# A change to a kernel

A Trainium2 kernel in raw Bass. Each change is traced through the code before it is run; then its result is given, and at the end why.

## The inputs

From the reference program:

~~~python
D_MODEL = 1024
BATCH = 1
SEQ = 256
DEPTH = 2
DEC_BATCH = 8
DEC_SEQ = 8
PAST_LEN = 2048
PAGE_SIZE = 128
MIX_WIDTH = D_MODEL
SGU_HEADS = 4
SGU_WIDTH = MIX_WIDTH // 2
SGU_HEAD_DIM = SGU_WIDTH // SGU_HEADS
CHUNK = 128
POOL_WINDOWS = (2, 4, 8, 16)
POOL_GROUPS = len(POOL_WINDOWS)
POOL_WIDTH = MIX_WIDTH - SGU_WIDTH
POOL_GROUP_DIM = POOL_WIDTH // POOL_GROUPS
POOL_BUF = max(POOL_WINDOWS) - 1
IN_WIDTH = 2 * SGU_WIDTH + POOL_WIDTH
D_FF = 7 * D_MODEL // 2
N_EXPERTS = 8
TOP_K = 2
N_DENSE = (DEPTH + 1) // 2
N_MOE = DEPTH // 2
EPS = 1e-6
kernel_name = 'hybrid_sgu_pool_adaln_decoder_step'
_drawn_inputs = setup_inputs
def setup_inputs(seed: int = 0) -> dict:
    key = jax.random.key(seed)
    ks = jax.random.split(key, 32)
    f32 = jnp.float32
    nrm = lambda k, shape, s: jax.random.normal(k, shape, f32) * s
    gain = lambda k, shape: 1.0 + nrm(k, shape, 0.02)
    return {
        'x_prompt': nrm(ks[0], (BATCH, SEQ, D_MODEL), 1.0),
        'x_sample': nrm(ks[1], (DEC_BATCH, DEC_SEQ, D_MODEL), 1.0),
        'state_pool': nrm(ks[2], (DEPTH, DEC_BATCH, POOL_BUF, POOL_WIDTH), 1.0),
        'c_prompt': nrm(ks[3], (BATCH, D_MODEL), 1.0),
        'c_sample': nrm(ks[4], (DEC_BATCH, D_MODEL), 1.0),
        'norm1_g': gain(ks[5], (DEPTH, D_MODEL)),
        'norm2_g': gain(ks[6], (DEPTH, D_MODEL)),
        'ada_w': nrm(ks[7], (DEPTH, D_MODEL, 6 * D_MODEL), 0.5 * D_MODEL ** -0.5),
        'ada_b': nrm(ks[8], (DEPTH, 6 * D_MODEL), 0.02),
        'w_in': nrm(ks[9], (DEPTH, D_MODEL, IN_WIDTH), D_MODEL ** -0.5),
        'v_norm_g': gain(ks[10], (DEPTH, SGU_WIDTH)),
        'v_norm_b': nrm(ks[11], (DEPTH, SGU_WIDTH), 0.02),
        'sgu_w': nrm(ks[12], (DEPTH, SGU_HEADS, CHUNK, CHUNK), CHUNK ** -0.5),
        'sgu_b': 1.0 + nrm(ks[13], (DEPTH, SGU_HEADS, CHUNK), 0.1),
        'pool_w': nrm(ks[14], (DEPTH, POOL_GROUPS, POOL_GROUP_DIM, POOL_GROUP_DIM), POOL_GROUP_DIM ** -0.5),
        'pool_scale': 1.0 + nrm(ks[15], (DEPTH, POOL_WIDTH), 0.1),
        'branch_a_g': gain(ks[16], (DEPTH, SGU_WIDTH)),
        'branch_b_g': gain(ks[17], (DEPTH, POOL_WIDTH)),
        'w_out': nrm(ks[18], (DEPTH, MIX_WIDTH, D_MODEL), MIX_WIDTH ** -0.5),
        'ffn_w1': nrm(ks[19], (N_DENSE, D_MODEL, D_FF), D_MODEL ** -0.5),
        'ffn_w3': nrm(ks[20], (N_DENSE, D_MODEL, D_FF), D_MODEL ** -0.5),
        'ffn_w2': nrm(ks[21], (N_DENSE, D_FF, D_MODEL), D_FF ** -0.5),
        'router_w': nrm(ks[22], (N_MOE, D_MODEL, N_EXPERTS), D_MODEL ** -0.5),
        'moe_w1': nrm(ks[23], (N_MOE, N_EXPERTS, D_MODEL, D_FF), D_MODEL ** -0.5),
        'moe_w3': nrm(ks[24], (N_MOE, N_EXPERTS, D_MODEL, D_FF), D_MODEL ** -0.5),
        'moe_w2': nrm(ks[25], (N_MOE, N_EXPERTS, D_FF, D_MODEL), D_FF ** -0.5),
        'final_g': gain(ks[26], (D_MODEL,)),
    }
def setup_inputs(seed=0):
    import zlib
    import numpy as np
    out = dict(_drawn_inputs(seed))
    spreads = {}
    factors = {'norm2_g': 3.449,
     'v_norm_g': 2.907,
     'v_norm_b': 2.82,
     'branch_a_g': 6.145,
     'branch_b_g': 6.316,
     'final_g': 2.777}
    for name, (base, spread) in spreads.items():
        noise = np.random.default_rng([zlib.crc32(name.encode()), seed]).standard_normal(out[name].shape)
        drawn = base * np.exp(spread * noise) if base else spread * noise
        out[name] = __import__('jax').numpy.asarray(drawn.astype(out[name].dtype))
    for name, factor in factors.items():
        out[name] = (out[name] * factor).astype(out[name].dtype)
    return out
~~~

## The kernel

This version passes the check below. Parts that the changes do not touch are left out, as marked.

~~~python
from contextlib import ExitStack
import numpy as np
import concourse.bass as bass
import concourse.mybir as mybir
F32 = mybir.dt.float32
F32R = mybir.dt.float32r
I32 = mybir.dt.int32
U32 = mybir.dt.uint32
ALU = mybir.AluOpType
ACT = mybir.ActivationFunctionType
AX = mybir.AxisListType
P = 128
D = 1024
KD = D // P
DEPTH = 2
NP_TOK = 256
NSEQ = 8
TS = 8
NS_TOK = NSEQ * TS
T = NP_TOK + NS_TOK
VBLK = (0, P, T - P)
BLK = [P, P, NS_TOK]
NBLK = len(BLK)
ROWS = 1 + NSEQ
NMOD = 6 * KD
QROWS = 32
H = 4
HALF = 512
BUF = 15
WIN = (2, 4, 8, 16)
BIAS_ROW = 96
PADP = 16
DFF = 3584
B = 512
KB = B // P
NSTEP = DFF // B
E = 8
EPS = 1e-6
NV = 84
R_N1, R_N2, R_ADAB, R_PS, R_AG, R_BG, R_FG = 0, 8, 16, 64, 68, 72, 76
RAW = 6
SPL = 3
EXTRA_MAX = 4
NI = E + EXTRA_MAX
AHEAD = 2
N_IN, N_OUT, N_FFN = 6, 4, 6 * NSTEP
FIRST_MOD = [(0, c) for c in range(4)]
IN_MOD = [[(l, c) for c in range(4, 10)] for l in range(DEPTH)]
GATE_MOD = [[(l, 10), (l, 11)] for l in range(DEPTH)]
NEXT_MOD = [(1, c) for c in range(4)]
def mixer_parts(l):
    parts = []
    for j in range(N_IN):
        parts += [("in", l, 1), ("ada", IN_MOD[l][j:j + 1])]
    parts += [("out", l, 3), ("ada", GATE_MOD[l])]
    return parts
PARTS = ([("ada", FIRST_MOD)] + mixer_parts(0) + [("ada", NEXT_MOD[0:1]), ("out", 0, 1), ("ada", NEXT_MOD[1:]),
         ("ffn", 0, N_FFN)] + mixer_parts(1) + [("out", 1, 1)])
KIND = []
BLOCK = {}
START, START_S = {}, {}
n_plain = n_split = 0
for part in PARTS:
    if part[0] == "ada":
        for key in part[1]:
            BLOCK[key] = n_plain // 2
            KIND += [(True, n_plain), (True, n_plain + 1)]
            n_plain += 2
    else:
        START.setdefault(part[0:2], len(KIND))
        START_S.setdefault(part[0:2], n_split)
        for _ in range(part[2]):
            KIND.append((False, n_split))
            n_split += 1
ROW_BANK = {n: 6 + n % 2 for n in range(n_plain // 2)}
FOLD_BANK = {n: 5 for n in range(n_plain // 2)}
# ... lines 77 to 82 left out
U_OF_PLAIN = [u for u, (plain, _) in enumerate(KIND) if plain]
U_OF_SPLIT = [u for u, (plain, _) in enumerate(KIND) if not plain]
U_MOE, S_MOE = len(KIND), n_split
S_IN = [START_S["in", l] for l in range(DEPTH)]
S_OUT = [START_S["out", l] for l in range(DEPTH)]
U_FFN, S_FFN = START["ffn", 0], START_S["ffn", 0]
def build_program(nc):
# ... lines 90 to 101 left out
    d = {n: nc.dram_tensor(f"in_{n}", s, F32, kind="ExternalInput").ap() for n, s in shapes.items()}
    d['tok_rows'] = nc.dram_tensor("tok_rows", (T, D), F32, kind="Internal").ap()
    d['item_rows'] = nc.dram_tensor("item_rows", (NI * P, D), F32, kind="Internal").ap()
    o = [nc.dram_tensor(f"out_{i}", s, F32, kind="ExternalOutput").ap() for i, s in enumerate(out_shapes)]
    with ExitStack() as ctx:
        write_program(nc, ctx, d, o)
def write_program(nc, ctx, d, o):
    def sb(name, shape, dt=F32):
        return ctx.enter_context(nc.sbuf_tensor(name, shape, dt))
    def sem(name):
        return ctx.enter_context(nc.semaphore(name))
# ... lines 113 to 117 left out
    ebase = sb("ebase", [P, E])
    raw = sb("raw", [P, RAW, KB, B])
    w_hi = sb("w_hi", [P, SPL, KB, B], F32R)
    w_lo = sb("w_lo", [P, SPL, KB, B], F32R)
    def views(name, dt, *phases):
        size = max(sum(int(np.prod(sh)) for sh in ph) for ph in phases)
# ... lines 124 to 138 left out
    (h_hi, h_lo, g_hi, g_lo), (xs_hi, xs_lo, gt_hi, gt_lo, gt2_hi, gt2_lo) = views(
        "split", F32R,
        [(KD, T), (KD, T), (KB, T), (KB, T)],
        [(KD, P), (KD, P), (KB, P), (KB, P), (KB, P), (KB, P)])
    x = sb("x", [P, KD, T])
    hf = sb("hf", [P, KD, T])
# ... lines 145 to 152 left out
    ident = sb("ident", [P, P])
    ones = sb("ones", [P, P])
    below = sb("below", [P, P])
    iota = sb("iota", [P, P])
# ... lines 157 to 185 left out
    ((_, xtok, gw_raw, gs_raw, buf_raw), (uT, v_gelu, v_norm, wa, wb, wsa, wsb), (facc, zero_rows, _, silu_t),
     (htok, xs_tok, e_silu, e_g, e_y, gt2s, oh, chosen, rank, over1, posn, tmpe,
      thr, tokid, at_least, item_id, item_no, slot_no,
      idx_f, posi_f, dsum, y_ss, y_sd, y_rs)) = views(
        "plain", F32,
        [(H, T), (NBLK, D), (DEPTH * H, P), (DEPTH * H, P), (DEPTH, HALF)],
        [(H, T), (NBLK, HALF), (NBLK, HALF), (H, PADP + NP_TOK), (H, PADP + NP_TOK),
         (H, NSEQ, BUF + TS), (H, NSEQ, BUF + TS)],
        [(KD, T), (D,), (H * T + NBLK * D - KD * T - D,), (KB, T)],
        [(NBLK, D), (D,), (B,), (B,), (D,), (D,),
         (2, NBLK, E), (NBLK, E), (NBLK, E), (NBLK, E), (NBLK, E), (NBLK, E),
# ... lines 197 to 210 left out
    NEWROWS = NS_TOK + BUF
    sps = hrow[:, 0:H * NEWROWS].rearrange("p (h t) -> p h t", t=NEWROWS)
    iota_i = rstd[:, 0:P].bitcast(I32)
    ps = ctx.enter_context(nc.psum_tensor("ps", [P, 8, 512], F32))
# ... lines 215 to 273 left out
    xtok_tr = sem("xtok_tr")
    xtok_cp = sem("xtok_cp")
# ... lines 276 to 311 left out
    N_C, N_VEC, N_X = 2, 8, 3
    block = ctx.enter_context(nc.Block())
    def wblock(w, r, c):
        return w[r * B:(r + 1) * B, c * B:(c + 1) * B].rearrange("(k p) n -> p k n", p=P)
    def step_units(w1, w3, w2, s):
        up = [wblock(w1, 0, s), wblock(w1, 1, s), wblock(w3, 0, s), wblock(w3, 1, s)] if s < NSTEP else []
        return up + ([wblock(w2, s - 1, 0), wblock(w2, s - 1, 1)] if s else [])
    def dyn_units(w1, w3, w2, s):
        def blk(w, r):
            return w[r * B:(r + 1) * B, bass.ts(s, B)].rearrange("(k p) n -> p k n", p=P)
        down = w2[bass.ts(s - 1, B), :]
        return [blk(w1, 0), blk(w1, 1), blk(w3, 0), blk(w3, 1)] + [
            down[:, c * B:(c + 1) * B].rearrange("(k p) n -> p k n", p=P) for c in range(2)]
    @block.sync
    def _(sp):
        def load(u, src):
            if u >= RAW:
                plain, n = KIND[u - RAW]
                sp.wait_ge(plain_used if plain else lo_ready, n + 1)
            sp.dma_start(raw[:, u % RAW], src).then_inc(raw_in[u % RAW], 16)
        def load_ada(blocks):
            for l, c in blocks:
                for r in range(2):
                    load(U_OF_PLAIN[2 * BLOCK[l, c] + r], wblock(d['ada_w'][l], r, c))
        def load_in(l, j):
            load(U_OF_SPLIT[S_IN[l] + j], wblock(d['w_in'][l], j % 2, j // 2))
        def load_out(l, j):
            load(U_OF_SPLIT[S_OUT[l] + j], wblock(d['w_out'][l], j % 2, j // 2))
        def load_mixer(l):
            for j in range(N_IN):
                load_in(l, j)
                load_ada(IN_MOD[l][j:j + 1])
            for j in range(3):
                load_out(l, j)
            load_ada(GATE_MOD[l])
# ... lines 347 to 366 left out
            def put(j, src, s=None):
                n = i * N_FFN + (S_MOE + j - RAW + 1)
                sp.wait_ge(lo_ready, n if s is None else n + s * 6)
                slot = (U_MOE + j) % RAW
                sp.dma_start(raw[:, slot], src).then_inc(raw_in[slot], 16)
# ... lines 372 to 402 left out
    def _(gp):
        steps = [0]
        def step(ins):
            steps[0] += 1
            ins.then_inc(pool_step, 1)
            gp.wait_ge(pool_step, steps[0])
        def load_layer(l):
            gp.dma_start(pw[:], d['pool_w'][l].rearrange("g c e -> c g e")).then_inc(layer_in, 16)
            gp.dma_start(g_bias, d['sgu_b'][l:l + 1]).then_inc(layer_in, 16)
            gp.dma_start(vng[:], d['v_norm_g'][l].partition_broadcast(P)).then_inc(layer_in, 16)
            gp.dma_start(vnb[:], d['v_norm_b'][l].partition_broadcast(P)).then_inc(layer_in, 16)
# ... lines 414 to 416 left out
        step(g.affine_select(out=ident[:], in_=ident[:], compare_op=ALU.not_equal, fill=1.0, base=0,
                             pattern=[[-1, P]], channel_multiplier=1))
        g.memset(ones[:], 1.0)
        step(g.memset(eps[:], EPS))
        g.nop().then_inc(const, 1)
        g.affine_select(out=below[:], in_=ones[:], compare_op=ALU.is_gt, fill=0.0, base=0,
                        pattern=[[1, P]], channel_multiplier=-1)
        step(g.iota(iota_i[:], pattern=[[1, P]], base=0, channel_multiplier=0))
# ... lines 425 to 476 left out
        def fetch():
            gp.indirect_dma_start(xs_tok, None, d['tok_rows'],
                                  bass.IndirectOffsetOnAxis(ap=idx_now[:, 0:1], axis=0)).then_inc(gath, 16)
# ... lines 480 to 505 left out
    def _(act):
        a = nc.scalar
        cur = [0]
        def hi(s, n=None):
            u = U_OF_SPLIT[s]
            act.wait_ge(raw_in[u % RAW], 16 * (u // RAW + 1))
            if s >= SPL:
                act.wait_ge(split_used, s - SPL + 1)
            a.activation(w_hi[:, s % SPL], raw[:, u % RAW], ACT.Copy).then_inc(hi_ready, 1)
        def hi_loop(u0, s0, j, t, per):
            act.wait_ge(raw_in[(u0 + j) % RAW], t * 16 + 16 * ((u0 + j) // RAW + 1))
            act.wait_ge(split_used, per + (s0 + j - SPL + 1))
            a.activation(w_hi[:, (s0 + j) % SPL], raw[:, (u0 + j) % RAW], ACT.Copy).then_inc(hi_ready, 1)
        def hi_to(s):
            while cur[0] < s:
                hi(cur[0])
                cur[0] += 1
# ... lines 523 to 535 left out
        def ada(l, c):
            n = BLOCK[l, c]
            act.wait_ge(plain_used, 2 * n + 2)
            if n >= 1:
                act.wait_ge(row_tr, n)
            a.activation(modrow[:], ps[:, ROW_BANK[n], :], ACT.Copy).then_inc(row_out, 1)
        def std(n, bank, width):
            act.wait_ge(ssum, n + 1)
            a.activation(stdt[:], ps[:, bank, 0:T], ACT.Sqrt, scale=1.0 / width, bias=eps[:]).then_inc(std_ready, 1)
        def norm_std(l, which):
            n = 2 * l + which
            for k in range(0, KD, 2):
                if n == 1 and k == 4:
                    hi_to(S_FFN + 2)
                if n:
                    act.wait_ge(x_new, 4 * (n - 1) + k // 2 + 1)
                else:
                    act.wait_ge(x_cp, k + 2)
                a.activation(sq[:, k:k + 2, :], x[:, k:k + 2, :], ACT.Square).then_inc(sq_ready, 1)
            std(4 * l + 3 * which, 0, D)
# ... lines 556 to 571 left out
        def project_in(l):
            s = S_IN[l]
            f = IN_MOD[l]
            hi_to(s + 3)
            ada(*f[0])
            act.wait_ge(split_used, s + 2)
            if l:
                act.wait_ge(h_ready, 12 * l)
                act.wait_ge(zero_out, 16 * EXTRA_MAX)
            a.activation(uT[:], ps[:, 0:H, 0:T], ACT.Gelu_apprx_tanh).then_inc(u_out, 1)
            ada(*f[1])
            hi_to(s + 4)
            ada(*f[2])
            hi_to(s + 5)
            act.wait_ge(split_used, s + 4)
            a.activation(v_gelu[:], ps[:, 4:4 + NBLK, :], ACT.Gelu_apprx_tanh).then_inc(v_out, 1)
            ada(*f[3])
            hi_to(s + 6)
            act.wait_ge(v_var, l + 1)
            a.activation(v_std[:], v_mv[:, :, 1], ACT.Sqrt, bias=eps[:]).then_inc(v_sd, 1)
            ada(*f[4])
            act.wait_ge(split_used, s + 6)
            a.activation(pp[:, :, PADP:], ps[:, 0:H, 0:NP_TOK], ACT.Copy).then_inc(p_out, 1)
            for gi in range(H):
                a.activation(sp_[:, l, gi, :, BUF:], ps[:, gi, NP_TOK:T].rearrange("p (b t) -> p b t", t=TS),
                             ACT.Copy)
            a.activation(sps[:, :, 0:NS_TOK], ps[:, 0:H, NP_TOK:T], ACT.Copy)
            a.activation(sps[:, :, NS_TOK:], ps[:, 0:H, NP_TOK - BUF:NP_TOK], ACT.Copy).then_inc(p_out, 1)
            act.wait_ge(st_tr, l + 1)
            if l:
                act.wait_ge(stored, 16 * (2 + 2 * l))
            a.activation(pst[0:NEWROWS], ps[0:NEWROWS, 4, :], ACT.Copy).then_inc(st_cp, 1)
        def mix_hi(l, k0, n_mix):
            for k in range(0, H, 2):
                act.wait_ge(mixed, n_mix + k // 2 + 1)
                a.activation(h_hi[:, k0 + k:k0 + k + 2, 0:T], hf[:, k0 + k:k0 + k + 2, :], ACT.Copy).then_inc(mixed_hi, 1)
        def mixer(l):
            ada(*IN_MOD[l][5])
            hi_to(S_OUT[l] + 3)
            def yb_copy(gi):
                act.wait_ge(pool_mm, H * l + gi + 1)
                a.activation(yb[:, gi, :], ps[:, 4, 0:T], ACT.Copy,
                             scale=vec[:, l, R_PS + gi:R_PS + gi + 1]).then_inc(yb_done, 1)
            yb_copy(0)
            yb_copy(1)
            ada(*GATE_MOD[l][0])
            act.wait_ge(ya_done, l + 1)
            for k in range(0, H, 2):
                a.activation(sq[:, k:k + 2, :], uT[:, k:k + 2, :], ACT.Square).then_inc(sq_ready, 1)
            std(4 * l + 1, 0, HALF)
            yb_copy(2)
            ada(*GATE_MOD[l][1])
            yb_copy(3)
            for k in range(0, H, 2):
                act.wait_ge(yb_done, H * l + k + 2)
                a.activation(sq[:, H + k:H + k + 2, :], yb[:, k:k + 2, :], ACT.Square).then_inc(sq_ready, 1)
            mix_hi(l, 0, 4 * l)
            if l == 0:
                ada(*NEXT_MOD[0])
            std(4 * l + 2, 4, HALF)
            mix_hi(l, H, 4 * l + 2)
            hi_to(S_OUT[l] + N_OUT)
            if l == 0:
                ada(*NEXT_MOD[1])
        def norm(l, which):
            norm_std(l, which)
            norm_affine(l, which)
# ... lines 639 to 652 left out
        def ffn_silu(used):
            act.wait_ge(split_used, used)
            a.activation(silu_t[:], ps[:, 0:KB, 0:T], ACT.Silu).then_inc(f_silu, 1)
        def ffn_hi(used, mul, out=g_hi):
            act.wait_ge(split_used, used)
            act.wait_ge(f_mul, mul)
            a.activation(out[:, 0:KB, :], g_f[:], ACT.Copy).then_inc(f_hi, 1)
        s0 = S_FFN
        hi_to(s0 + 4)
# ... lines 662 to 700 left out
        a.activation(e_silu.rearrange("p (k b t) -> p k b t", k=KD, t=TS),
                     mod[:, 1, 5 * KD:6 * KD, 1:ROWS].unsqueeze(3).to_broadcast([P, KD, NSEQ, TS]),
                     ACT.Copy).then_inc(gt2_wide, 1)
        act.wait_ge(top_done, 1)
# ... lines 705 to 709 left out
        def xs_split_hi(n):
            act.wait_ge(xs_tr, n)
            a.activation(xs_hi[:], ps[:, 6:8, :].rearrange("p a (b c) -> p (a b) c", c=P), ACT.Copy).then_inc(xhi, 1)
# ... lines 713 to 717 left out
            def e_up(j, s=None):
                k = i * N_FFN if s is None else i * N_FFN + s * 6
                turn = i * (N_FFN // RAW) if s is None else i * (N_FFN // RAW) + s
                hi_loop(U_MOE, S_MOE, j, turn, k)
            def e_silu_step(s):
                act.wait_ge(split_used, i * N_FFN + (S_MOE + 2) if s is None else i * N_FFN + s * 6 + (S_MOE - 2 + 2))
                act.wait_ge(e_mu, i * NSTEP + 1 if s is None else i * NSTEP + s + 1)
                a.activation(e_silu[:], ps[:, 0, :], ACT.Silu).then_inc(e_si, 1)
            def gt_split(n, out):
                act.wait_ge(e_tr, n)
                a.activation(out, ps[:, 2, :].rearrange("p (a b) -> p a b", b=P), ACT.Copy).then_inc(e_hi, 1)
# ... lines 729 to 750 left out
        def y_first(b):
            n = BLK[b]
            act.wait_ge(y_in[b], 32)
            a.activation(y0[b][0:n], y0[b][0:n], ACT.Copy, scale=gate[0:n, 0, b:b + 1]).then_inc(y_gate, 1)
        def y_norm(b):
            n = BLK[b]
            act.wait_ge(y_sum, b + 1)
            a.activation(y0[b][0:n], y1[b][0:n], ACT.Square, accum_out=y_ss[0:n, b:b + 1]).then_inc(y_std, 1)
            act.wait_ge(y_std, 2 * b + 1)
            a.activation(y_sd[0:n, b:b + 1], y_ss[0:n, b:b + 1], ACT.Sqrt, scale=1.0 / D,
                         bias=eps[0:n]).then_inc(y_std, 1)
# ... lines 762 to 768 left out
    def _(ve):
# ... lines 770 to 772 left out
        def step(ins):
            steps[0] += 1
            ins.then_inc(dve, 1)
            ve.wait_ge(dve, steps[0])
        def lo(s):
            u = U_OF_SPLIT[s]
            ve.wait_ge(hi_ready, s + 1)
            v.tensor_tensor(w_lo[:, s % SPL], raw[:, u % RAW], w_hi[:, s % SPL].bitcast(F32),
                            ALU.subtract).then_inc(lo_ready, 1)
        def lo_loop(u0, s0, j, per):
            ve.wait_ge(hi_ready, per + (s0 + j + 1))
            v.tensor_tensor(w_lo[:, (s0 + j) % SPL], raw[:, (u0 + j) % RAW], w_hi[:, (s0 + j) % SPL].bitcast(F32),
                            ALU.subtract).then_inc(lo_ready, 1)
        def lo_to(s):
            while cur[0] < s:
                lo(cur[0])
                cur[0] += 1
        ve.wait_ge(const, 1)
        v.tensor_reduce(fold[:], ident[:].rearrange("p (q c) -> p c q", q=KB)[:, 0:ROWS, :], AX.X,
                        ALU.add).then_inc(fold_ready, 1)
        ve.wait_ge(zeroed, 1)
# ... lines 794 to 806 left out
        def weights_in(l):
            ve.wait_ge(prep_tr, 11 + 2 * l)
            ins = v.tensor_copy(gw[:, l], ps[:, 4, :].rearrange("p (h t) -> p h t", t=P))
            if l == 0:
                ins = v.tensor_copy(gs[:], ps[:, 5, :].rearrange("p (l h t) -> p l h t", l=DEPTH, t=NS_TOK))
            ins.then_inc(prep_cp, 1)
            ve.wait_ge(prep_tr, 12 + 2 * l)
            v.tensor_copy(sp_[:, l, :, :, 0:BUF],
                          ps[:, 6, 0:H * NSEQ * BUF].rearrange("p (g b r) -> p g b r", g=H, r=BUF)).then_inc(prep_cp, 1)
        def ada_add(l, c):
            ve.wait_ge(row_tr, BLOCK[l, c] + 1)
            v.tensor_tensor(mod[:, l, 4 * c:4 * c + 4, :],
                            ps[:, FOLD_BANK[BLOCK[l, c]], 0:4 * ROWS].rearrange("p (m r) -> p m r", r=ROWS),
                            vec[:, l, R_ADAB + 4 * c:R_ADAB + 4 * c + 4].unsqueeze(2).to_broadcast([P, 4, ROWS]),
                            ALU.add).then_inc(mod_add, 1)
        def ada_gain(l, which):
            ve.wait_ge(mod_add, BLOCK[l, 6 * which + 3] + 1)
            r = (R_N1, R_N2)[which]
            c = (3 * which + 1) * KD
            step(v.scalar_tensor_tensor(out=gain[:, l, which], in0=mod[:, l, c:c + KD, :], scalar=1.0,
                                        in1=vec[:, l, r:r + KD].unsqueeze(2).to_broadcast([P, KD, ROWS]),
                                        op0=ALU.add, op1=ALU.mult))
        def norm_rstd(l, which):
            ve.wait_ge(std_ready, 4 * l + 3 * which + 1)
            step(v.reciprocal(rstd[:], stdt[:]))
        def norm_scale(k):
            step(v.tensor_tensor(hf[:, k:k + 2, :], x[:, k:k + 2, :],
                                 rstd[:].unsqueeze(1).to_broadcast([P, 2, T]), ALU.mult))
        def norm(l, which):
            n = 2 * l + which
            if n:
                norm_rstd(l, which)
            def scale_pair(b):
                k = 2 * b
                if n:
                    norm_scale(k)
                smp_v = hf[:, k:k + 2, NP_TOK:T].rearrange("p k (b t) -> p k b t", t=TS)
                gn = gain[:, l, which, k:k + 2, 1:ROWS].unsqueeze(3).to_broadcast([P, 2, NSEQ, TS])
                sh = mod[:, l, 3 * KD * which + k:3 * KD * which + k + 2, 1:ROWS].unsqueeze(3).to_broadcast(
                    [P, 2, NSEQ, TS])
                step(v.tensor_tensor(smp_v, smp_v, gn, ALU.mult))
                v.tensor_tensor(smp_v, smp_v, sh, ALU.add).then_inc(scaled, 1)
            def lo_pair(b):
                k = 2 * b
                ve.wait_ge(hhi, 4 * n + b + 1)
                ve.wait_ge(scaled, 4 * n + b + 1)
                v.tensor_tensor(h_lo[:, k:k + 2, 0:T], hf[:, k:k + 2, :], h_hi[:, k:k + 2, 0:T].bitcast(F32),
                                ALU.subtract).then_inc(h_ready, 1)
# ... lines 855 to 873 left out
        def project_in(l):
            s, f = S_IN[l], IN_MOD[l]
            if l == 0:
                lo_to(s + 2)
                weights_in(0)
            lo_to(s + 3)
            if l == 0:
                weights_in(1)
            ada_add(*f[0])
            lo_to(s + 4)
            ada_add(*f[1])
            lo_to(s + 5)
            ada_add(*f[2])
            ve.wait_ge(v_out, l + 1)
            if l:
                ve.wait_ge(v_stored, 32 * l)
            for j in range(NBLK * H):
                ins = v.bn_stats(v_stat[:, j, :], v_gelu[:, j // H, (j % H) * P:(j % H + 1) * P])
            step(ins)
            for j in range(NBLK * H):
                ins = v.bn_aggr(v_mv[:, j, :], v_stat[:, j, :])
            ins.then_inc(v_var, 1)
            lo_to(s + 6)
            ve.wait_ge(v_sd, l + 1)
            ve.wait_ge(layer_in, 64 * (l + 1))
            ve.wait_ge(v_var, l + 1)
            step(v.reciprocal(v_rstd[:], v_std[:]))
            for j in range(NBLK * H):
                cols = slice((j % H) * P, (j % H + 1) * P)
                ins = v.tensor_scalar(v_norm[:, j // H, cols], v_gelu[:, j // H, cols], v_mv[:, j, 0:1],
                                      v_rstd[:, j:j + 1], ALU.subtract, ALU.mult)
            step(ins)
            step(v.tensor_tensor(v_norm[:], v_norm[:], vng[:].unsqueeze(1).to_broadcast([P, NBLK, HALF]),
                                 ALU.mult))
            v.tensor_tensor(v_norm[:], v_norm[:], vnb[:].unsqueeze(1).to_broadcast([P, NBLK, HALF]),
                            ALU.add).then_inc(v_done, 1)
            ada_add(*f[3])
            ada_add(*f[4])
# ... lines 912 to 932 left out
        def branch_scale(l, n_std, src, k0, row):
            ve.wait_ge(std_ready, n_std)
            step(v.reciprocal(rstd[:], stdt[:]))
            for k in range(H):
                ins = v.scalar_tensor_tensor(out=hf[:, k0 + k, :], in0=src[:, k, :],
                                             scalar=vec[:, l, row + k:row + k + 1], in1=rstd[:],
                                             op0=ALU.mult, op1=ALU.mult)
                if k % 2:
                    ins.then_inc(mixed, 1)
        def branch_lo(k0, n_mix):
            for k in range(0, H, 2):
                ve.wait_ge(mixed_hi, n_mix + k // 2 + 1)
                v.tensor_tensor(h_lo[:, k0 + k:k0 + k + 2, 0:T], hf[:, k0 + k:k0 + k + 2, :],
                                h_hi[:, k0 + k:k0 + k + 2, 0:T].bitcast(F32), ALU.subtract).then_inc(h_ready, 1)
        def mixer(l):
            pooled(l)
            lo_to(S_OUT[l] + 2)
            ve.wait_ge(gate_mm, l + 1)
            v.tensor_tensor(uT[:], uT[:], ps[:, 0:H, 0:T], ALU.mult).then_inc(ya_done, 1)
            ada_add(*IN_MOD[l][5])
            lo_to(S_OUT[l] + 3)
            branch_scale(l, 4 * l + 2, uT, 0, R_AG)
            for key in GATE_MOD[l]:
                ada_add(*key)
            branch_lo(0, 4 * l)
            branch_scale(l, 4 * l + 3, yb, H, R_BG)
            branch_lo(H, 4 * l + 2)
            ada_gain(l, 1)
            if l == 0:
                ada_add(*NEXT_MOD[0])
        pairs = [0]
        def residual(l, mod_chunk, k, src):
            gt = mod[:, l, mod_chunk + k:mod_chunk + k + 2, :]
            for q in range(2):
                v.scalar_tensor_tensor(out=x[:, k + q, 0:NP_TOK], in0=src[:, q, 0:NP_TOK], scalar=gt[:, q, 0:1],
                                       in1=x[:, k + q, 0:NP_TOK], op0=ALU.mult, op1=ALU.add)
            if pairs[0]:
                ve.wait_ge(x_new, pairs[0])
            step(v.tensor_tensor(smp[:].rearrange("p k (b t) -> p k b t", t=TS),
                                 src[:, :, NP_TOK:T].rearrange("p k (b t) -> p k b t", t=TS),
                                 gt[:, :, 1:ROWS].unsqueeze(3).to_broadcast([P, 2, NSEQ, TS]), ALU.mult))
            v.tensor_tensor(x[:, k:k + 2, NP_TOK:T], x[:, k:k + 2, NP_TOK:T], smp[:], ALU.add).then_inc(x_new, 1)
            pairs[0] += 1
        def project_out(l):
            s = S_OUT[l]
            lo_to(s + 4)
            if l == 0:
                ada_add(*NEXT_MOD[1])
            for c in range(2):
                if c and l == 0:
                    lo_to(S_FFN + 2)
                ve.wait_ge(split_used, s + 2 * c + 2)
                for m in (0, 2):
                    residual(l, 2 * KD, 4 * c + m, ps[:, 4 * c + m:4 * c + m + 2, :])
# ... lines 987 to 998 left out
        def ffn_mul(used, n):
            ve.wait_ge(split_used, used)
            ve.wait_ge(f_silu, n)
            v.tensor_tensor(g_f[:], silu_t[:], ps[:, KB:2 * KB, 0:T], ALU.mult).then_inc(f_mul, 1)
        def ffn_lo(n, hi_=g_hi, out=g_lo):
            ve.wait_ge(f_hi, n)
            ve.wait_ge(f_mul, n)
            v.tensor_tensor(out[:, 0:KB, :], g_f[:], hi_[:, 0:KB, :].bitcast(F32), ALU.subtract).then_inc(f_lo, 1)
        def ffn_add(c, used, own):
            ve.wait_ge(split_used, used)
            ve.wait_ge(f_add, own)
            half = facc[:, 4 * c:4 * c + 4, :]
            v.tensor_tensor(half, half, ps[:, 4 * c:4 * c + 4, 0:T], ALU.add).then_inc(f_add, 1)
# ... lines 1012 to 1035 left out
        ve.wait_ge(f_add, 15)
        for k in range(0, KB, 2):
            residual(0, 5 * KD, k, facc[:, k:k + 2, :])
        ffn_add(1, s1 + 38, 15)
        ve.wait_ge(f_add, 16)
        for k in range(KB, KD, 2):
            residual(0, 5 * KD, k, facc[:, k:k + 2, :])
        norm(1, 0)
# ... lines 1044 to 1064 left out
        for j in range(2):
            ins = v.tensor_tensor(oh[:, j], iota[:, 0:E].unsqueeze(1).to_broadcast([P, NBLK, E]),
                                  topf[:, :, j].unsqueeze(2).to_broadcast([P, NBLK, E]), ALU.is_equal)
        step(ins)
        v.tensor_tensor(chosen[:], oh[:, 0], oh[:, 1], ALU.add).then_inc(chosen_r, 1)
# ... lines 1070 to 1072 left out
        step(ins)
        step(v.tensor_tensor(tokid[:], tokid[:], pidx[:, 0:1].unsqueeze(1).to_broadcast([P, 2, NBLK]), ALU.add))
        ve.wait_ge(rank_mm, 1)
        step(v.tensor_copy(cnt[:], ps[:, 1, NBLK * E:NBLK * E + E]))
# ... lines 1077 to 1088 left out
        v.tensor_scalar(over1[:], rank[:], float(P), None, ALU.is_ge)
        step(v.tensor_scalar(posn[:], iota[:, 0:E].unsqueeze(1).to_broadcast([P, NBLK, E]), float(P), None,
                             ALU.mult))
        step(v.tensor_tensor(posn[:], posn[:], rank[:], ALU.add))
        step(v.tensor_tensor(over1[:], over1[:], eoff[:].unsqueeze(1).to_broadcast([P, NBLK, E]), ALU.mult))
        step(v.tensor_tensor(posn[:], posn[:], over1[:], ALU.add))
        for j in range(2):
            step(v.tensor_tensor(tmpe[:], oh[:, j], posn[:], ALU.mult))
            step(v.tensor_reduce(pos[:, j], tmpe[:], AX.X, ALU.add))
        places = pos[:].rearrange("p j b -> p (j b)")
        step(v.tensor_tensor(at_least[:], places.unsqueeze(2).to_broadcast([P, 2 * NBLK, NI + 3]),
                             thr[:].unsqueeze(1).to_broadcast([P, 2 * NBLK, NI + 3]), ALU.is_ge))
        v.tensor_tensor(item_id[:], at_least[:, :, 0:NI + 2], at_least[:, :, 1:NI + 3], ALU.subtract)
        step(v.tensor_reduce(item_no[:], at_least[:, :, 1:NI + 3], AX.X, ALU.add))
        step(v.scalar_tensor_tensor(out=slot_no[:], in0=item_no[:], scalar=-float(P), in1=places,
                                    op0=ALU.mult, op1=ALU.add))
        v.tensor_tensor(item_id[:], item_id[:], tokid[:].rearrange("p j b -> p (j b)").unsqueeze(2).to_broadcast(
            [P, 2 * NBLK, NI + 2]), ALU.mult)
        ve.wait_ge(tok_tr, NBLK)
# ... lines 1108 to 1127 left out
        def xs_split_lo(n):
            ve.wait_ge(xs_tr, n)
            ve.wait_ge(xhi, n)
            v.tensor_tensor(xs_lo[:], ps[:, 6:8, :].rearrange("p a (b c) -> p (a b) c", c=P),
                            xs_hi[:].bitcast(F32), ALU.subtract).then_inc(xlo, 1)
# ... lines 1133 to 1136 left out
            def e_lo_unit(j, s=None):
                lo_loop(U_MOE, S_MOE, j, i * N_FFN if s is None else i * N_FFN + s * 6)
            def e_mul(s):
                if s is None:
                    ve.wait_ge(split_used, i * N_FFN + (S_MOE + 4))
                    ve.wait_ge(e_si, i * NSTEP + 1)
                else:
                    ve.wait_ge(split_used, i * N_FFN + s * 6 + (S_MOE - 2 + 4))
                    ve.wait_ge(e_si, i * NSTEP + s + 1)
                v.tensor_tensor(e_g[:], e_silu[:], ps[:, 1, :], ALU.mult).then_inc(e_mu, 1)
            def gt_split(n, hi_part, out):
                ve.wait_ge(e_hi, n)
                v.tensor_tensor(out, ps[:, 2, :].rearrange("p (a b) -> p a b", b=P),
                                hi_part.bitcast(F32), ALU.subtract).then_inc(e_lo, 1)
            def e_step(s):
                for j in range(2):
                    e_lo_unit(j, s)
                gt_split(i * NSTEP + s, gt_hi, gt_lo)
                for j in range(2, 4):
                    e_lo_unit(j, s)
                e_mul(s)
                e_lo_unit(4, s)
            for j in range(2, 6):
                e_lo_unit(j)
            e_mul(None)
            with ve.Fori(1, NSTEP - 1) as s:
                e_step(s)
                e_lo_unit(5, s)
            e_step(NSTEP - 1)
            gt_split(i * NSTEP + NSTEP, gt2_hi, gt2_lo)
            xs_split_lo(i + 2)
            e_lo_unit(N_FFN - 1)
            e_lo_unit(N_FFN)
            e_lo_unit(N_FFN + 1)
        def y_total(b):
            n = BLK[b]
            ve.wait_ge(y_gate, b + 1)
            step(v.scalar_tensor_tensor(out=y1[b][0:n], in0=y1[b][0:n], scalar=gate[0:n, 1, b:b + 1],
                                        in1=y0[b][0:n], op0=ALU.mult, op1=ALU.add))
            ve.wait_ge(gt2_cp, 2)
            step(v.tensor_tensor(y1[b][0:n], y1[b][0:n], (gt2p if b < 2 else gt2s)[0:n], ALU.mult))
            ve.wait_ge(xtok_cp, NBLK)
            v.tensor_tensor(y1[b][0:n], y1[b][0:n], x_tok[0:n, b, :], ALU.add).then_inc(y_sum, 1)
        def y_scale(b):
            n = BLK[b]
            ve.wait_ge(y_std, 2 * b + 2)
            step(v.reciprocal(y_rs[0:n, b:b + 1], y_sd[0:n, b:b + 1]))
            ve.wait_ge(fg_in, 16)
            v.scalar_tensor_tensor(out=y1[b][0:n], in0=y1[b][0:n], scalar=y_rs[0:n, b:b + 1], in1=fgain[0:n],
                                   op0=ALU.mult, op1=ALU.mult).then_inc(y_done, 1)
        y_total(0)
        y_total(1)
        y_scale(0)
        y_total(2)
        y_scale(1)
        y_scale(2)
    @block.tensor
    def _(pe):
        t_ = nc.tensor
        def mm3(out, a_hi, a_lo, b_hi, b_lo, first_, last_):
            t_.matmul(out, a_hi, b_hi, start=first_, stop=False)
            t_.matmul(out, a_hi, b_lo, start=False, stop=False)
            return t_.matmul(out, a_lo, b_hi, start=False, stop=last_)
        pe.wait_ge(const, 1)
        pe.wait_ge(act_c, 1)
        for k in range(KD):
            ins = t_.transpose(ps[:, 0, k * ROWS:(k + 1) * ROWS], cs_row[:, k * P:(k + 1) * P], ident[0:ROWS, 0:ROWS])
        ins.then_inc(prep_tr, 1)
        def ada(l, c):
            n = BLOCK[l, c]
            if n >= 1:
                pe.wait_ge(row_out, n if ROW_BANK[n] == ROW_BANK[n - 1] or n == 1 else n - 1)
            for r in range(2):
                u = U_OF_PLAIN[2 * n + r]
                pe.wait_ge(raw_in[u % RAW], 16 * (u // RAW + 1))
                for k in range(KB):
                    ins = t_.matmul(ps[QROWS * k:QROWS * (k + 1), ROW_BANK[n], :], cT[:, r * KB + k, :],
                                    raw[:, u % RAW, k, :], start=(r == 0), stop=(r == 1))
                ins.then_inc(plain_used, 1)
        def ada_tr(l, c):
            n = BLOCK[l, c]
            pe.wait_ge(row_out, n + 1)
            if n >= 1:
                pe.wait_ge(mod_add, n)
            else:
                pe.wait_ge(fold_ready, 1)
            for m in range(4):
                ins = t_.matmul(ps[:, FOLD_BANK[n], m * ROWS:(m + 1) * ROWS], modrow[:, m * P:(m + 1) * P], fold[:],
                                start=True, stop=True)
            ins.then_inc(row_tr, 1)
        def ada_run(blocks, before=None):
            for key in blocks:
                ada(*key)
                if before:
                    ada_tr(*before)
                before = key
            return before
        def sum_squares(n_sq, k0, k1, bank):
            for k in range(k0, k1):
                if k % 2 == 0:
                    pe.wait_ge(sq_ready, n_sq + (k - k0) // 2 + 1)
                ins = t_.matmul(ps[:, bank, 0:T], ones[:], sq[:, k, :], start=(k == k0), stop=(k == k1 - 1))
            ins.then_inc(ssum, 1)
        pe.wait_ge(prep_cp, 1)
        ada(0, 0)
        pe.wait_ge(x_in, 16 * N_X)
        for k in range(KD):
            if k >= 2:
                pe.wait_ge(x_cp, k - 1)
            for b in range(NBLK):
                n = BLK[b]
                ins = t_.transpose(ps[:, 2 + k % 2, b * P:b * P + n], xtok[0:n, b, k * P:(k + 1) * P],
                                   ident[0:n, 0:n])
            ins.then_inc(prep_tr, 1)
# ... lines 1251 to 1279 left out
        def unit(s):
            pe.wait_ge(lo_ready, s + 1)
            return w_hi[:, s % SPL], w_lo[:, s % SPL]
        def project_in(l):
            s = S_IN[l]
            for c in range(3):
                for r in range(2):
                    j = 2 * c + r
                    if j == 3:
                        pe.wait_ge(u_out, l + 1)
                    if j == 5:
                        pe.wait_ge(v_out, l + 1)
                    if l == 0 and j in (1, 2):
                        weights_tr(j - 1)
                    if j >= 2:
                        ada_tr(*IN_MOD[l][j - 2])
                    if j >= 1:
                        ada(*IN_MOD[l][j - 1])
                    if l == 0 and j == 2:
                        pe.wait_ge(prep_cp, 6)
                    if j in (2, 4):
                        pe.wait_ge(mod_add, BLOCK[IN_MOD[l][j - 2]] + 1)
                    wh, wl = unit(s + 2 * c + r)
                    for k in range(KB):
                        kk = r * KB + k
                        if c == 0:
                            pe.wait_ge(h_ready, 12 * l + kk // 2 + 1)
                        if c == 1:
                            for b in range(NBLK):
                                tk = slice(VBLK[b], VBLK[b] + P)
                                ins = mm3(ps[:, 4 + b, :], h_hi[:, kk, tk], h_lo[:, kk, tk], wh[:, k, :], wl[:, k, :],
                                          kk == 0, kk == KD - 1)
                        else:
                            for m in range(4):
                                mc = slice(m * P, (m + 1) * P)
                                out = ps[:, m, 0:T]
                                t_.matmul(out, wh[:, k, mc], h_hi[:, kk, 0:T], start=(kk == 0), stop=False)
                                t_.matmul(out, wh[:, k, mc], h_lo[:, kk, 0:T], start=False, stop=False)
                                ins = t_.matmul(out, wl[:, k, mc], h_hi[:, kk, 0:T], start=False, stop=(kk == KD - 1))
                    ins.then_inc(split_used, 1)
        def state_rows(l):
            pe.wait_ge(p_out, 2 * (l + 1))
            pe.wait_ge(v_out, l + 1)
            for gi in range(H):
                ins = t_.transpose(ps[0:NEWROWS, 4, gi * P:(gi + 1) * P], sps[:, gi, :], ident[:])
            ins.then_inc(st_tr, 1)
        def mix_gate(l):
            after = {2: 0, 3: 1}
            pe.wait_ge(masked, 1)
            pe.wait_ge(v_done, l + 1)
            pe.wait_ge(layer_in, 64 * (l + 1))
            for h in range(H):
                hc = slice(h * P, (h + 1) * P)
                bias_one = ones[BIAS_ROW:BIAS_ROW + 1, :]
                for n in range(2):
                    tk = slice(n * P, (n + 1) * P)
                    t_.matmul(ps[:, h, tk], v_norm[:, n, hc], gw[:, l, h, :], start=True, stop=False)
                    t_.matmul(ps[:, h, tk], bias_one, g_bias[:, h, :], start=False, stop=True)
                tk = slice(NP_TOK, T)
                t_.matmul(ps[:, h, tk], v_norm[NS_TOK:P, 2, hc], gs[NS_TOK:P, l, h, :], start=True, stop=False)
                ins = t_.matmul(ps[:, h, tk], bias_one,
                                g_bias[:, h, 0:TS].unsqueeze(1).to_broadcast([1, NSEQ, TS]),
                                start=False, stop=True)
                if h == H - 1:
                    ins.then_inc(gate_mm, 1)
                if h in after:
                    mix_pool(l, after[h])
        def mix_pool(l, gi):
            if gi:
                pe.wait_ge(yb_done, H * l + gi)
            else:
                pe.wait_ge(d_done, l + 1)
                pe.wait_ge(st_cp, l + 1)
            dj, djs = (wb, wsb) if gi % 2 == 0 else (wa, wsa)
            t_.matmul(ps[:, 4, 0:NP_TOK], pw[:, gi, :], dj[:, gi, PADP:], start=True, stop=True)
            t_.matmul(ps[:, 4, NP_TOK:T], pw[:, gi, :], djs[:, gi, :, BUF:], start=True,
                      stop=True).then_inc(pool_mm, 1)
        def mixer(l):
            ada_tr(*IN_MOD[l][4])
            ada(*IN_MOD[l][5])
            state_rows(l)
            mix_gate(l)
            ada_tr(*IN_MOD[l][5])
            ada(*GATE_MOD[l][0])
            pe.wait_ge(ya_done, l + 1)
            sum_squares(12 * l + 4, 0, H, 0)
            mix_pool(l, 2)
            ada_tr(*GATE_MOD[l][0])
            ada(*GATE_MOD[l][1])
            mix_pool(l, 3)
            ada_tr(*GATE_MOD[l][1])
            if l == 0:
                ada(*NEXT_MOD[0])
            sum_squares(12 * l + 6, H, KD, 4)
            if l == 0:
                ada_tr(*NEXT_MOD[0])
        def project_out(l):
            s = S_OUT[l]
            for c in range(2):
                for r in range(2):
                    wh, wl = unit(s + 2 * c + r)
                    if l == 0 and (c, r) == (0, 1):
                        ada(*NEXT_MOD[1])
                    if l == 0 and (c, r) == (1, 0):
                        ada_tr(*NEXT_MOD[1])
                        pe.wait_ge(mod_add, BLOCK[NEXT_MOD[1]] + 1)
                    pe.wait_ge(h_ready, 12 * l + 4 + 2 * (r + 1))
                    for k in range(KB):
                        kk = r * KB + k
                        for m in range(4):
                            mc = slice(m * P, (m + 1) * P)
                            out = ps[:, 4 * c + m, 0:T]
                            t_.matmul(out, wh[:, k, mc], h_hi[:, kk, 0:T], start=(kk == 0), stop=False)
                            t_.matmul(out, wh[:, k, mc], h_lo[:, kk, 0:T], start=False, stop=False)
                            ins = t_.matmul(out, wl[:, k, mc], h_hi[:, kk, 0:T], start=False, stop=(kk == KD - 1))
                    ins.then_inc(split_used, 1)
        project_in(0)
        mixer(0)
        pe.wait_ge(mod_add, BLOCK[NEXT_MOD[0]] + 1)
        project_out(0)
        sum_squares(8, 0, KD, 0)
        pe.wait_ge(x_new, 4)
        ada_tr(*ada_run(NEXT_MOD[2:]))
        pe.wait_ge(mod_add, BLOCK[NEXT_MOD[-1]] + 1)
        def up(wh, wl, r, bank0, fresh=False):
            for k in range(KB):
                kk = r * KB + k
                if fresh:
                    pe.wait_ge(h_ready, 8 + kk // 2 + 1)
                for m in range(4):
                    mc = slice(m * P, (m + 1) * P)
                    out = ps[:, bank0 + m, 0:T]
                    t_.matmul(out, wh[:, k, mc], h_hi[:, kk, 0:T], start=(kk == 0), stop=False)
                    t_.matmul(out, wh[:, k, mc], h_lo[:, kk, 0:T], start=False, stop=False)
                    ins = t_.matmul(out, wl[:, k, mc], h_hi[:, kk, 0:T], start=False, stop=(kk == KD - 1))
            ins.then_inc(split_used, 1)
        def down(wh, wl, bank0, gh=g_hi, gl=g_lo):
            for k in range(KB):
                for m in range(4):
                    mc = slice(m * P, (m + 1) * P)
                    out = ps[:, bank0 + m, 0:T]
                    t_.matmul(out, wh[:, k, mc], gh[:, k, :], start=(k == 0), stop=False)
                    t_.matmul(out, wh[:, k, mc], gl[:, k, :], start=False, stop=False)
                    ins = t_.matmul(out, wl[:, k, mc], gh[:, k, :], start=False, stop=(k == KB - 1))
            ins.then_inc(split_used, 1)
        def ffn_unit(j, per):
            pe.wait_ge(lo_ready, per + (S_FFN + 4 + j + 1))
            sl = (S_FFN + 4 + j) % SPL
            return w_hi[:, sl], w_lo[:, sl]
        for j in range(4):
            up(*unit(S_FFN + j), j % 2, 4 * (j // 2), j < 2)
        def ffn_down(s):
            pe.wait_ge(f_lo, s)
        with pe.Fori(1, NSTEP) as s:
            per = (s - 1) * 6
            for j in range(4):
                if j == 0:
                    pe.wait_ge(f_add, s * 2 - 1)
                    pe.wait_ge(f_silu, s)
                if j == 2:
                    pe.wait_ge(f_mul, s)
                    pe.wait_ge(f_add, s * 2)
                up(*ffn_unit(j, per), j % 2, 4 * (j // 2))
            ffn_down(s)
            pe.wait_ge(f_silu, s + 1)
            down(*ffn_unit(4, per), 0)
            pe.wait_ge(f_mul, s + 1)
            down(*ffn_unit(5, per), 4)
        pe.wait_ge(f_add, 13)
        pe.wait_ge(f_lo, 7)
        down(*unit(S_FFN + 40), 0, h_hi, h_lo)
        pe.wait_ge(f_add, 14)
        down(*unit(S_FFN + 41), 4, h_hi, h_lo)
        sum_squares(12, 0, KD, 0)
        project_in(1)
        mixer(1)
        pe.wait_ge(mod_add, BLOCK[GATE_MOD[1][-1]] + 1)
        project_out(1)
        sum_squares(20, 0, KD, 0)
        pe.wait_ge(rw_in, 16)
        pe.wait_ge(scaled, 16)
        pe.wait_ge(affine, 32)
        for b in range(NBLK):
            n = BLK[b]
            for k in range(KD):
                ins = t_.matmul(ps[0:n, 0, b * E:(b + 1) * E], hf[:, k, b * P:b * P + n], rw[:, k, :],
                                start=(k == 0), stop=(k == KD - 1))
        ins.then_inc(log_mm, 1)
        for b in range(NBLK):
            n = BLK[b]
            for k in range(KD):
                ins = t_.transpose(ps[0:n, 2 + 2 * b + k // 4, (k % 4) * P:(k % 4 + 1) * P],
                                   hf[:, k, b * P:b * P + n], ident[:])
            ins.then_inc(tok_tr, 1)
        pe.wait_ge(chosen_r, 1)
        for b in range(NBLK):
            n = BLK[b]
            for q in range(b):
                t_.matmul(ps[0:n, 1, b * E:(b + 1) * E], ones[:, 0:n], chosen[:, q, :], start=(q == 0), stop=False)
            t_.matmul(ps[0:n, 1, b * E:(b + 1) * E], below[0:n, 0:n], chosen[0:n, b, :], start=(b == 0), stop=True)
        for b in range(NBLK):
            n = BLK[b]
            ins = t_.matmul(ps[:, 1, NBLK * E:(NBLK + 1) * E], ones[0:n, :], chosen[0:n, b, :], start=(b == 0),
                            stop=(b == NBLK - 1))
        ins.then_inc(rank_mm, 1)
        pe.wait_ge(x_new, 12)
        for b in range(NBLK):
            n = BLK[b]
            pe.wait_ge(tok_cp, b + 1)
            for k in range(KD):
                ins = t_.transpose(ps[0:n, 2 + 2 * b + k // 4, (k % 4) * P:(k % 4 + 1) * P],
                                   x[:, k, b * P:b * P + n], ident[:])
            ins.then_inc(xtok_tr, 1)
        def xs_transpose():
            for k in range(KD):
                ins = t_.transpose(ps[:, 6 + k // 4, (k % 4) * P:(k % 4 + 1) * P], xs_tok[:, k * P:(k + 1) * P], ident[:])
            ins.then_inc(xs_tr, 1)
        pe.wait_ge(slot_ready, 1)
        for q in range(2 * NBLK):
            n = BLK[q % NBLK]
            ins = t_.matmul(ps[:, 0, 0:NI + 2], slot_oh[0:n, q, :], item_id[0:n, q, :], start=(q == 0),
                            stop=(q == 2 * NBLK - 1))
        ins.then_inc(idx_mm, 1)
        for b, n, first_bank in ((0, P, 2), (2, NS_TOK, 4)):
            pe.wait_ge(xtok_cp, 1 if b == 0 else 2)
            if b:
                pe.wait_ge(gt2_wide, 1)
            for k in range(KD):
                m = mod[:, 1, 5 * KD + k, :]
                src = m[:, 0:1].to_broadcast([P, P]) if b == 0 else e_silu[:, k * NS_TOK:(k + 1) * NS_TOK]
                ins = t_.matmul(ps[0:n, first_bank + k // 4, (k % 4) * P:(k % 4 + 1) * P], src, ident[:],
                                start=True, stop=True)
            ins.then_inc(gt2_tr, 1)
        pe.wait_ge(xtok_cp, NBLK)
        pe.wait_ge(gath, 16)
        xs_transpose()
        pe.wait_ge(routed, 1)
        n_items = pe.value_load(table[0:1, EXTRA_MAX:EXTRA_MAX + 1], min_val=E, max_val=E + EXTRA_MAX)
        with pe.Fori(0, n_items) as i:
            def e_unit(j, s=None):
                k = i * N_FFN if s is None else i * N_FFN + s * 6
                pe.wait_ge(lo_ready, k + (S_MOE + j + 1))
                return w_hi[:, (S_MOE + j) % SPL], w_lo[:, (S_MOE + j) % SPL]
            def e_up(w, r, bank):
                for k in range(KB):
                    kk = r * KB + k
                    ins = mm3(ps[:, bank, :], xs_hi[:, kk, :], xs_lo[:, kk, :], w[0][:, k, :], w[1][:, k, :],
                              kk == 0, kk == KD - 1)
                ins.then_inc(split_used, 1)
            def e_transpose(n):
                pe.wait_ge(e_mu, n + 1)
                for m in range(KB):
                    ins = t_.transpose(ps[:, 2, m * P:(m + 1) * P], e_g[:, m * P:(m + 1) * P], ident[:])
                ins.then_inc(e_tr, 1)
            def e_down(w, c, first_, last_, gh=gt_hi, gl=gt_lo):
                for k in range(KB):
                    ins = mm3(ps[:, 3 + c, :], gh[:, k, :], gl[:, k, :], w[0][:, k, :], w[1][:, k, :],
                              first_ and k == 0, last_ and k == KB - 1)
                ins.then_inc(split_used, 1)
            def e_step(s, j0, sreg, first_, tail=False):
                pe.wait_ge(e_si, i * NSTEP + s)
                e_up(e_unit(j0, sreg), 0, 0)
                e_up(e_unit(j0 + 1, sreg), 1, 0)
# ... lines 1543 to 1556 left out
            for j in range(4):
                e_up(e_unit(j), j % 2, j // 2)
            e_step(1, 4, None, True)
            with pe.Fori(2, NSTEP - 1) as s:
                e_step(s, -2, s, False)
            e_step(NSTEP - 1, 4 + 6 * (NSTEP - 2), None, False, True)
            pe.wait_ge(e_lo, i * NSTEP + NSTEP)
            for c in range(2):
                e_down(e_unit(40 + c), c, False, True, gt2_hi, gt2_lo)
def kernel(**inputs):
    import concourse.bacc as bacc
    from concourse.bass_utils import run_bass_kernel_spmd
    nc = bacc.Bacc("TRN2", target_bir_lowering=False, num_devices=1, dynamic_dma_scratch_size=1024)
    build_program(nc)
    arrays = {f"in_{n}": np.ascontiguousarray(a) for n, a in inputs.items()}
    r = run_bass_kernel_spmd(nc, [arrays], core_ids=[0]).results[0]
    return tuple(r[f"out_{i}"] for i in range(6))
~~~

## The check

Each version is built for the chip and then run in the instruction-level simulator with its race detector on. The run must end, and the outputs must be finite and agree with the reference within bounds. A version can fail by a data race, a semaphore race, a deadlock, NaN or inf, wrong values, a read of memory that it has not written, or a refusal by the build. The simulator fills memory that was never written with NaN and refuses most reads of bytes that still belong to an earlier tile. The race detector takes semaphore waits and drains, with what follows from them, as order. Queue order serves between TensorE's matmuls and transposes, except in the row-tile case below; on another engine it does not order a compute instruction's write after an earlier compute instruction's read, whatever the distance. It also counts as data races, when nothing orders them, two engines on one PSUM bank and 32-partition quadrant, reads included; two matmuls from different row tiles of one tiling mode into one bank and quadrant; and two Pool instructions in which different Q7 cores both read or both write the same 16 partitions, the cores being counted from each operand's start partition. A wait on an engine's compute instruction covers its earlier compute instructions. Most reads of SBUF or PSUM bytes last written under another tensor's name are refused, padding included.

## Change 1, to the kernel above

~~~diff
--- before.py
+++ after.py
@@ -1197,7 +1197,11 @@
             t_.matmul(out, a_hi, b_hi, start=first_, stop=False)
             t_.matmul(out, a_hi, b_lo, start=False, stop=False)
             return t_.matmul(out, a_lo, b_hi, start=False, stop=last_)
+        def spin(n, bank):
+            for _ in range(n):
+                t_.matmul(ps[:, bank, :], ones[:], ones[:].unsqueeze(1).to_broadcast([P, KB, P]), start=True, stop=True)
         pe.wait_ge(const, 1)
+        spin(5, 3)
         pe.wait_ge(act_c, 1)
         for k in range(KD):
             ins = t_.transpose(ps[:, 0, k * ROWS:(k + 1) * ROWS], cs_row[:, k * P:(k + 1) * P], ident[0:ROWS, 0:ROWS])
@@ -1373,6 +1377,7 @@
             sum_squares(12 * l + 6, H, KD, 4)
             if l == 0:
                 ada_tr(*NEXT_MOD[0])
+                spin(4, 2)
         def project_out(l):
             s = S_OUT[l]
             for c in range(2):
@@ -1451,11 +1456,13 @@
         pe.wait_ge(f_add, 14)
         down(*unit(S_FFN + 41), 4, h_hi, h_lo)
         sum_squares(12, 0, KD, 0)
+        spin(11, 2)
         project_in(1)
         mixer(1)
         pe.wait_ge(mod_add, BLOCK[GATE_MOD[1][-1]] + 1)
         project_out(1)
         sum_squares(20, 0, KD, 0)
+        spin(8, 7)
         pe.wait_ge(rw_in, 16)
         pe.wait_ge(scaled, 16)
         pe.wait_ge(affine, 32)
@@ -1490,6 +1497,7 @@
                 ins = t_.transpose(ps[0:n, 2 + 2 * b + k // 4, (k % 4) * P:(k % 4 + 1) * P],
                                    x[:, k, b * P:b * P + n], ident[:])
             ins.then_inc(xtok_tr, 1)
+        spin(3, 7)
         def xs_transpose():
             for k in range(KD):
                 ins = t_.transpose(ps[:, 6 + k // 4, (k % 4) * P:(k % 4 + 1) * P], xs_tok[:, k * P:(k + 1) * P], ident[:])
~~~

### Trace

1. The hunks in order.
 - Hunk 1 defines `spin(n, bank)`: n matmuls of `ones[:]` against `ones` broadcast to [P, KB, P], into all of `ps[:, bank, :]`, start and stop set, no wait, no increment. It calls `spin(5, 3)` after `const`.
 - Hunk 2 calls `spin(4, 2)` in `mixer(0)`, after `ada_tr(*NEXT_MOD[0])`.
 - Hunk 3 calls `spin(11, 2)` after `sum_squares(12, ...)`, and `spin(8, 7)` after `sum_squares(20, ...)`.
 - Hunk 4 calls `spin(3, 7)` after the x transposes that raise `xtok_tr`.
 - No semaphore count or allocation changes.

2. Is the operand legal? `ones` is F32 [128, 128]. The moving side is 4 × 128 = 512 columns, and the output is 512 fp32 = 2 KiB, exactly one bank, as the Trainium skill allows for one matmul. A 3-D broadcast moving operand against a 2-D output already appears in the `g_bias` matmul. Both operands start at partition 0 and use the full array.

3. Is `ones` written before `spin(5, 3)`? Pool issues `g.memset(ones[:], 1.0)`, then `step(g.memset(eps[:], EPS))`, whose wait covers the earlier memset, then `g.nop().then_inc(const, 1)`. PE's `pe.wait_ge(const, 1)` stands ahead of the spin. In the printed PE code, bank 3 is next used by the xtok transposes (k odd), later in the same TensorE queue, where PSUM writes land in issue order. No printed line of another engine reads bank 3 before those transposes.

4. `spin(4, 2)`: who may still read bank 2? `mix_gate(0)` wrote banks 0 to 3. DVE reads them in `v.tensor_tensor(uT[:], uT[:], ps[:, 0:H, 0:T], ALU.mult).then_inc(ya_done, 1)`. PE passed `pe.wait_ge(ya_done, l + 1)` before `sum_squares(4, 0, H, 0)`, well ahead. ACT's later `std` reads are of banks 0 and 4, and the ada traffic is in 5, 6 and 7. `project_out(0)` then rewrites bank 2 with start at kk == 0, on the same queue.

5. `spin(11, 2)`: the last reader of bank 2 is the down result's `ffn_add` on banks 0:4. DVE waits `f_add` 15 before `residual(0, 5 * KD, 0, ...)`, which raises `x_new` to 5. ACT's Square at n = 2 waits for 4·1 + 0 + 1 = 5, then raises `sq_ready`, and `sum_squares(12, ...)` waits for 13 to 16. The read is therefore finished. ACT's following `std` reads bank 0, not 2, and `project_in(1)` starts bank 2 afresh.

6. `spin(8, 7)`: the last reader of bank 7 is `residual` with c = 1, m = 2, the twelfth pair. ACT's Square for k = 6 at n = 3 waits for `x_new` 4·2 + 3 + 1 = 12, and the last wait of `sum_squares(20, ...)` is `sq_ready` 24. Closed by that chain. Token transposes for b = 2 write banks 6 and 7 later on PE, so nothing live is lost.

7. `spin(3, 7)`: is bank 7 free here? The loop just above writes `ps[0:n, 2 + 2 * b + k // 4, ...]`.
 - b = 0 fills banks 2 and 3; b = 1 fills 4 and 5; b = 2 fills partitions 0 to 63 of banks 6 and 7. For b = 2, k = 4 to 7 lands in bank 7.
 - The last transpose raises `xtok_tr` to 3, announcing that this data may be copied out.
 - The next PE instruction is the first spin matmul into all 128 partitions of bank 7. The only wait for this block was `pe.wait_ge(tok_cp, b + 1)`, which concerns the earlier contents, before the transposes.

8. Does any line hold the spin until the copy? The copier into `x_tok` is left out, so its engine and exact wait are not visible. PE's own guards show which banks it drains: `xtok_cp` 1 before gt2 enters banks 2 and 3, 2 before 4 and 5, and `pe.wait_ge(xtok_cp, NBLK)` before `xs_transpose` writes banks 6 and 7. That last wait comes after the spin, the slot matmuls and gt2. So the copy of block 2, released by `xtok_tr` 3, and the spin's writes to bank 7 have no order between them. The quadrants 0 to 31 and 32 to 63 are shared, so there is also a bank conflict between PE and the copying engine.

9. Consequence for values: where the spin lands first, `x_tok[0:64, 2, 512:1024]` becomes 128.0, the sum of 128 ones, and `y_total(2)` adds it. If the hidden copy waited for some later PE instruction, it would be ordered but read 128.0 every time. Either way the sampled tokens' result is lost.

10. Weighing: four calls are closed by `const`, `ya_done`, and the `sq_ready` chains. The fifth overwrites bank 7 after its transposes are released and before `xtok_cp` 3. The forecast is a data race on PSUM bank 7; wrong values are the second possibility, should the unseen copy wait later than `xtok_tr`.

Verdict before the run: it fails with a data race (chance of passing: 3 in 100).

### Result

The version failed with a data race.

~~~text
PsumBankConflict: PSUM bank conflict (core 0): Activation READ(ps) and the earlier PE WRITE(ps) both use PSUM bank 7, partitions 0-31, and nothing orders them: the earlier instruction is PE instruction #3506 and engine Activation is only synchronized with PE instructions through #3503.
Prior Instruction I-4687 :  PE Matmult out=[dt.float32@ps_set+3584:[[4096, 128], [1, 512]]] in=[dt.float32@ones_set:[[128, 128], [0, 4], [1, 128]], dt.float32@ones_set:[[128, 128], [1, 128]]] start_tensor_calc=True stop_tensor_calc=True tile_size=(128, 128) tile_position=(0, 0) 
Current Instruction I-1172 : ACT Activation wait:S[xtok_tr]>=3 out=[dt.float32@mix_set+2048:[[3072, 64], [1, 1024]]] in=[dt.float32@ps_set+3072:[[4096, 64], [1, 1024]], 0, 1, 0] func=ActivationFunctionType.Copy  update:S[xtok_cp]++1
~~~

## Trying a fix

Steps 7 and 8 found it: the PE WRITE is `spin(3, 7)`, the Activation READ is block 2's copy behind `xtok_tr` 3, and #3503 ends its transposes. A repair can put that spin behind `xtok_cp` 3; PE's existing wait supplies this without an earlier stall.

~~~diff
--- before.py
+++ after.py
@@ -1498,5 +1498,4 @@
                                    x[:, k, b * P:b * P + n], ident[:])
             ins.then_inc(xtok_tr, 1)
-        spin(3, 7)
         def xs_transpose():
             for k in range(KD):
@@ -1520,4 +1519,5 @@
             ins.then_inc(gt2_tr, 1)
         pe.wait_ge(xtok_cp, NBLK)
+        spin(3, 7)
         pe.wait_ge(gath, 16)
         xs_transpose()
~~~

The three matmuls now follow all three `xtok_cp` increments, so bank 7 has been copied out, and `xs_transpose` rewrites both halves of it later on TensorE. No wait or count is added, so no deadlock is expected. The gather wait remains the gap that the spin fills. The other four calls precede the reported instruction and are closed by the chains in steps 3 to 6. The small risk left is an unseen reader of bank 7. Chance of passing: 95 in 100.

The patched version passed the check.

The pass confirms that bank 7 is free once `xtok_cp` reaches 3; the patched version was not run on a chip. The patch cures the fault and adds no wait. It gives up the spin ahead of the slot matmuls. The forecast's "remains the gap" is false: the failing version's next wait was `pe.wait_ge(slot_ready, 1)`. Another place, not tried, is bank 0 after that wait, just before the slot matmuls restart it.

## Why change 1 failed

The deciding rule comes from the check: two engines on one PSUM bank and quadrant need an order, reads included. The Trainium skill states the same collision for hardware. Before the change, `pe.wait_ge(xtok_cp, NBLK)` stood between these transposes and the next write to bank 7, in `xs_transpose`.

A chip would be harmed: the skill gives a `PSUM_COLLISION` error and wrong reads for overlapping accesses (not run).

The trace in hindsight. The forecast was right, by the true cause. Steps 7 and 8 decided it, and both hold.

Recounted: `x_new` 5 and 12, `sq_ready` 13 to 16 and 24, bank 7 for b = 2 with k = 4 to 7, 512 columns per spin, and 128.0 as the sum of 128 ones.

Step 8 inferred the copy's place from PE's guards because its lines are left out. The message settles that it is on Activation and waits for `xtok_tr` 3, so step 9's alternative of a later wait falls away. The other four spin calls also stand in the patched version, which passed.

To carry over. When adding a dummy matmul just after an increment that hands a PSUM bank to a reader, find the wait by which the kernel takes that bank back, and check that the new write comes after it or uses a bank, or quadrants of it, with no pending reader.
